# Second expert bias taken out of the per-expert product and added once per token tile through a transposed dense gate matrix

A Trainium2 kernel in raw Bass, reviewed for correctness before it was run.

## The reference

~~~python
import math
import jax
import jax.numpy as jnp
from jax import lax
import numpy as np
D_MODEL = 1024
BATCH = 1
SEQ = 512
DEPTH = 1
DEC_BATCH = 8
DEC_SEQ = 4
PAST_LEN = 512
PAGE_SIZE = 128
ATTN_W = D_MODEL // 2
POOL_W = D_MODEL - ATTN_W
HEAD_DIM = 64
QK_HEAD = 2 * HEAD_DIM
VAL_DIM = 2 * HEAD_DIM
N_HEADS = ATTN_W // VAL_DIM
QK_W = N_HEADS * QK_HEAD
POOL_WINDOWS = (2, 4, 8, 16)
N_POOL_GROUPS = len(POOL_WINDOWS)
POOL_GROUP_W = POOL_W // N_POOL_GROUPS
POOL_BUF = max(POOL_WINDOWS) - 1
IN_W = POOL_W + 2 * QK_W + N_HEADS * VAL_DIM
MIX_W = POOL_W + N_HEADS * VAL_DIM
N_EXPERTS = 32
TOP_K = 4
D_FF = D_MODEL
SWIGLU_LIMIT = 7.0
SWIGLU_ALPHA = 1.702
EXPERT_BLOCK = 128
Q_BLOCK = 128
RMS_EPS = 1e-6
NEG_INF = -1e30
kernel_name = 'hymba_pool_diffattn_moe_step'
def _rmsnorm(x, g):
    xf = x.astype(jnp.float32)
    y = xf * lax.rsqrt(jnp.mean(xf * xf, axis=-1, keepdims=True) + RMS_EPS)
    return (y * g.astype(jnp.float32)).astype(x.dtype)
def _pool_mix(u_ext, pos0, n_out, pool_w, pool_scale):
    B, L, _ = u_ext.shape
    ug = u_ext.astype(jnp.float32).reshape(B, L, N_POOL_GROUPS, POOL_GROUP_W)
    cs = jnp.cumsum(ug, axis=1)
    pos = (pos0 + jnp.arange(L)).astype(jnp.float32)
    diffs = []
    for g, w in enumerate(POOL_WINDOWS):
        c = cs[:, :, g]
        c_prev = jnp.pad(c, ((0, 0), (w, 0), (0, 0)))[:, :L]
        cnt = jnp.minimum(float(w), pos + 1.0)
        diffs.append((c - c_prev) / cnt[None, :, None] - ug[:, :, g])
    d = jnp.stack(diffs, axis=2)[:, L - n_out:]
    out = jnp.einsum('btgc,gce->btge', d.astype(pool_w.dtype), pool_w)
    return (out.reshape(B, n_out, POOL_W) * pool_scale).astype(u_ext.dtype)
def _diff_attn_block(q, qpos, k, v, kpos, slopes, lam):
    s = jnp.einsum('bqhcd,bkhcd->bhcqk', q, k, preferred_element_type=jnp.float32) * (HEAD_DIM ** -0.5)
    dist = (qpos[:, None] - kpos[None, :]).astype(jnp.float32)
    s = s - slopes[None, :, None, None, None] * dist
    s = jnp.where(dist >= 0.0, s, NEG_INF)
    p = jax.nn.softmax(s, axis=-1)
    a = p[:, :, 0] - lam * p[:, :, 1]
    return jnp.einsum('bhqk,bkhe->bqhe', a.astype(v.dtype), v, preferred_element_type=jnp.float32)
def _diff_attention(q, k, v, qpos, kpos, slopes, lam):
    B, T = q.shape[0], q.shape[1]
    qb = Q_BLOCK if T % Q_BLOCK == 0 else T
    nb = T // qb
    qs = q.reshape(B, nb, qb, N_HEADS, 2, HEAD_DIM).swapaxes(0, 1)
    ps = qpos.reshape(nb, qb)
    out = lax.map(lambda a: _diff_attn_block(a[0], a[1], k, v, kpos, slopes, lam), (qs, ps))
    return out.swapaxes(0, 1).reshape(B, T, N_HEADS, VAL_DIM)
def _moe(h, router_w, router_b, w1, b1, w2, b2):
    N, D = h.shape
    logits = jnp.matmul(h, router_w, preferred_element_type=jnp.float32) + router_b.astype(jnp.float32)
    top_v, top_e = lax.top_k(logits, TOP_K)
    gates = jax.nn.softmax(top_v, axis=-1)
    A = N * TOP_K
    e_flat = top_e.reshape(A)
    g_flat = gates.reshape(A)
    tok_flat = jnp.arange(A, dtype=jnp.int32) // TOP_K
    order = jnp.argsort(e_flat)
    e_sorted = e_flat[order]
    counts = jnp.bincount(e_flat, length=N_EXPERTS)
    padded = (counts + EXPERT_BLOCK - 1) // EXPERT_BLOCK * EXPERT_BLOCK
    starts = jnp.cumsum(counts) - counts
    pad_ends = jnp.cumsum(padded)
    pad_starts = pad_ends - padded
    dest = pad_starts[e_sorted] + jnp.arange(A, dtype=jnp.int32) - starts[e_sorted]
    n_blocks = -(-A // EXPERT_BLOCK) + N_EXPERTS
    P = n_blocks * EXPERT_BLOCK
    row_tok = jnp.full((P,), N, jnp.int32).at[dest].set(tok_flat[order])
    row_gate = jnp.zeros((P,), jnp.float32).at[dest].set(g_flat[order])
    block_e = jnp.minimum(jnp.searchsorted(pad_ends, jnp.arange(n_blocks, dtype=jnp.int32) * EXPERT_BLOCK, side='right'), N_EXPERTS - 1)
    h_pad = jnp.concatenate([h, jnp.zeros((1, D), h.dtype)], axis=0)
    xb = h_pad[row_tok].reshape(n_blocks, EXPERT_BLOCK, D)
    def expert_block(args):
        xe, e = args
        a = xe @ w1[e] + b1[e]
        glu = jnp.minimum(a[:, 0::2], SWIGLU_LIMIT)
        lin = jnp.clip(a[:, 1::2], -SWIGLU_LIMIT, SWIGLU_LIMIT)
        act = glu * jax.nn.sigmoid(SWIGLU_ALPHA * glu) * (lin + 1.0)
        return act @ w2[e] + b2[e]
    yb = lax.map(expert_block, (xb, block_e)).reshape(P, D)
    y = jnp.zeros((N + 1, D), jnp.float32).at[row_tok].add(yb.astype(jnp.float32) * row_gate[:, None])
    return y[:N].astype(h.dtype)
def _layer(x, pos0, pool_prefix, k_prefix, v_prefix, lambda_init,
           norm1_g, w_in, pool_w, pool_scale, lq1, lk1, lq2, lk2, subln_g,
           w_out, norm2_g, router_w, router_b, w1, b1, w2, b2):
    B, T, D = x.shape
    xn = _rmsnorm(x, norm1_g)
    z = xn @ w_in
    u = z[..., :POOL_W]
    q = z[..., POOL_W:POOL_W + QK_W].reshape(B, T, N_HEADS, 2, HEAD_DIM)
    k_new = z[..., POOL_W + QK_W:POOL_W + 2 * QK_W].reshape(B, T, N_HEADS, QK_HEAD)
    v_new = z[..., POOL_W + 2 * QK_W:].reshape(B, T, N_HEADS, VAL_DIM)
    u_ext = u if pool_prefix is None else jnp.concatenate([pool_prefix.astype(u.dtype), u], axis=1)
    pool_pos0 = pos0 - (u_ext.shape[1] - T)
    pool_out = _pool_mix(u_ext, pool_pos0, T, pool_w, pool_scale)
    new_pool = u_ext[:, u_ext.shape[1] - POOL_BUF:]
    k_all = k_new if k_prefix is None else jnp.concatenate([k_prefix.astype(k_new.dtype), k_new], axis=1)
    v_all = v_new if v_prefix is None else jnp.concatenate([v_prefix.astype(v_new.dtype), v_new], axis=1)
    Lk = k_all.shape[1]
    qpos = pos0 + jnp.arange(T, dtype=jnp.int32)
    kpos = jnp.arange(Lk, dtype=jnp.int32)
    slopes = jnp.exp2(-8.0 * (jnp.arange(N_HEADS, dtype=jnp.float32) + 1.0) / N_HEADS)
    f32 = jnp.float32
    lam = (jnp.exp(jnp.sum(lq1.astype(f32) * lk1.astype(f32)))
           - jnp.exp(jnp.sum(lq2.astype(f32) * lk2.astype(f32))) + lambda_init)
    o = _diff_attention(q, k_all.reshape(B, Lk, N_HEADS, 2, HEAD_DIM), v_all, qpos, kpos, slopes, lam)
    o = (_rmsnorm(o, subln_g) * (1.0 - lambda_init)).astype(x.dtype).reshape(B, T, N_HEADS * VAL_DIM)
    mix = jnp.concatenate([pool_out, o], axis=-1) @ w_out
    h = x + mix
    ff = _moe(_rmsnorm(h, norm2_g).reshape(B * T, D), router_w, router_b, w1, b1, w2, b2)
    h = h + ff.reshape(B, T, D)
    return h, new_pool, k_new, v_new
def setup_inputs(seed: int = 0) -> dict:
    key = jax.random.key(seed)
    ks = jax.random.split(key, 26)
    f32 = jnp.float32
    n_pages = PAST_LEN // PAGE_SIZE
    n_used = DEC_BATCH * n_pages
    n_phys = n_used + max(1, n_used // 4)
    def nrm(k, shape, s):
        return jax.random.normal(k, shape, f32) * s
    page_table = jax.random.permutation(ks[5], n_phys)[:n_used].reshape(DEC_BATCH, n_pages).astype(jnp.int32)
    return {
        'x_prompt': nrm(ks[0], (BATCH, SEQ, D_MODEL), 1.0),
        'x_sample': nrm(ks[1], (DEC_BATCH, DEC_SEQ, D_MODEL), 1.0),
        'state_pool': nrm(ks[2], (DEPTH, DEC_BATCH, POOL_BUF, POOL_W), 1.0),
        'cache_k': nrm(ks[3], (DEPTH, n_phys, PAGE_SIZE, N_HEADS, QK_HEAD), 1.0),
        'cache_v': nrm(ks[4], (DEPTH, n_phys, PAGE_SIZE, N_HEADS, VAL_DIM), 1.0),
        'page_table': page_table,
        'norm1_g': 1.0 + nrm(ks[6], (DEPTH, D_MODEL), 0.02),
        'w_in': nrm(ks[7], (DEPTH, D_MODEL, IN_W), D_MODEL ** -0.5),
        'pool_w': nrm(ks[8], (DEPTH, N_POOL_GROUPS, POOL_GROUP_W, POOL_GROUP_W), POOL_GROUP_W ** -0.5),
        'pool_scale': 1.0 + nrm(ks[9], (DEPTH, POOL_W), 0.1),
        'lambda_q1': nrm(ks[10], (DEPTH, HEAD_DIM), 0.1),
        'lambda_k1': nrm(ks[11], (DEPTH, HEAD_DIM), 0.1),
        'lambda_q2': nrm(ks[12], (DEPTH, HEAD_DIM), 0.1),
        'lambda_k2': nrm(ks[13], (DEPTH, HEAD_DIM), 0.1),
        'subln_g': 1.0 + nrm(ks[14], (DEPTH, VAL_DIM), 0.02),
        'w_out': nrm(ks[15], (DEPTH, MIX_W, D_MODEL), MIX_W ** -0.5),
        'norm2_g': 1.0 + nrm(ks[16], (DEPTH, D_MODEL), 0.02),
        'router_w': nrm(ks[17], (DEPTH, D_MODEL, N_EXPERTS), D_MODEL ** -0.5),
        'router_b': nrm(ks[18], (DEPTH, N_EXPERTS), 0.01),
        'w1': nrm(ks[19], (DEPTH, N_EXPERTS, D_MODEL, 2 * D_FF), D_MODEL ** -0.5),
        'b1': nrm(ks[20], (DEPTH, N_EXPERTS, 2 * D_FF), 0.01),
        'w2': nrm(ks[21], (DEPTH, N_EXPERTS, D_FF, D_MODEL), D_FF ** -0.5),
        'b2': nrm(ks[22], (DEPTH, N_EXPERTS, D_MODEL), 0.01),
        'normf_g': 1.0 + nrm(ks[23], (D_MODEL,), 0.02),
    }
def reference(x_prompt, x_sample, state_pool, cache_k, cache_v, page_table,
              norm1_g, w_in, pool_w, pool_scale, lambda_q1, lambda_k1, lambda_q2, lambda_k2,
              subln_g, w_out, norm2_g, router_w, router_b, w1, b1, w2, b2, normf_g):
    dec_batch, n_pages = page_table.shape
    past_len = n_pages * cache_k.shape[2]
    hp = x_prompt
    hs = x_sample
    pool_p, pool_s, kp_l, vp_l, ks_l, vs_l = [], [], [], [], [], []
    for l in range(DEPTH):
        lambda_init = 0.8 - 0.6 * math.exp(-0.3 * l)
        params = (norm1_g[l], w_in[l], pool_w[l], pool_scale[l], lambda_q1[l], lambda_k1[l],
                  lambda_q2[l], lambda_k2[l], subln_g[l], w_out[l], norm2_g[l],
                  router_w[l], router_b[l], w1[l], b1[l], w2[l], b2[l])
        hp, pp, kp, vp = _layer(hp, 0, None, None, None, lambda_init, *params)
        k_past = cache_k[l][page_table].reshape(dec_batch, past_len, N_HEADS, QK_HEAD)
        v_past = cache_v[l][page_table].reshape(dec_batch, past_len, N_HEADS, VAL_DIM)
        hs, ps, kss, vss = _layer(hs, past_len, state_pool[l], k_past, v_past, lambda_init, *params)
        pool_p.append(pp)
        pool_s.append(ps)
        kp_l.append(kp)
        vp_l.append(vp)
        ks_l.append(kss)
        vs_l.append(vss)
    y_prompt = _rmsnorm(hp, normf_g)
    y_sample = _rmsnorm(hs, normf_g)
    return (y_prompt, y_sample, jnp.stack(pool_p), jnp.stack(pool_s), jnp.stack(kp_l), jnp.stack(vp_l), jnp.stack(ks_l), jnp.stack(vs_l))
_drawn_inputs = setup_inputs
def setup_inputs(seed=0):
    import zlib
    import numpy as np
    out = dict(_drawn_inputs(seed))
    spreads = {}
    factors = {'lambda_q1': 3.948, 'b1': 8.0, 'b2': 8.0, 'normf_g': 2.903}
    for name, (base, spread) in spreads.items():
        noise = np.random.default_rng([zlib.crc32(name.encode()), seed]).standard_normal(out[name].shape)
        drawn = base * np.exp(spread * noise) if base else spread * noise
        out[name] = jnp.asarray(drawn.astype(out[name].dtype))
    for name, factor in factors.items():
        out[name] = (out[name] * factor).astype(out[name].dtype)
    return out
~~~

## The kernel before

This version passed the check below.

Parts that the change does not touch are left out, as marked.

~~~python
import math
from contextlib import ExitStack
import numpy as np
import concourse.bass as bass
from concourse import mybir
ALU = mybir.AluOpType
ACT = mybir.ActivationFunctionType
F32 = mybir.dt.float32
F32R = mybir.dt.float32r
I32 = mybir.dt.int32
U32 = mybir.dt.uint32
AX = mybir.AxisListType.X
P = 128
D = 1024
SEQ = 512
NB = 8
NS = 4
NTOK = SEQ + NB * NS
TILES = [(0, 128), (128, 128), (256, 128), (384, 128), (512, 32)]
NT = len(TILES)
H = 4
HD = 64
PAST = 512
PAGES = 4
POOLW = 512
BUF = 15
P_STEP = 5 * 64 + 32
NE = 32
TOPK = 4
KT = D // P
EPS = 1e-6
LAMBDA_INIT = 0.2
LIMIT = 7.0
GATED_TOP = 7.0 / (1.0 + math.exp(-1.702 * 7.0))
WINDOWS = (2, 4, 8, 16)
SLOPES = [2.0 ** (-8.0 * (h + 1) / H) for h in range(H)]
MASKED = 1e34
RAW, RAW_OWN, RING = 6, 4, 4
CH = 2048
W1C, W2C = 8, 4
PER = W1C + W2C
PRO = 12
TABLE = NE + 3
SPARE = NE + 2
UNUSED = 65536.0
A_V, A_QT, A_KT, A_DIST = 0, 2560, 4736, 6912
A_KN, A_BAND, A_US = 8000, 10560, 12352
A_XN, A_SQ1 = 8000, 9024
A_P, A_A, A_AT, A_ON, A_SQ = 8000, 10048, 11072, 12096, 12608
A_S, A_PT = 10240, 11328
A_H, A_XG, A_OH = 0, 5120, 6144
A_ACT, A_L, A_RAW = 7168, 8192, 9216
A_G2, A_H2T, A_SQ2, A_RW = 8192, 6144, 9216, 5120
A_RT, A_TRI, A_CUM = 5376, 5888, 10240
A_LAM, A_GSUB = 12864, 13120
ARENA = 13312
FINAL = (4, 0, 1, 2, 3)
SLOT_H = (0, 1, 3, 4, 2)
C_ID, C_IOTA = 0, 128
C_TOK = C_IOTA + 640
C_NEGM, C_M0, C_M1, C_SLOPE = C_TOK + 5, C_TOK + 6, C_TOK + 7, C_TOK + 8
C_EYE = C_TOK + 9
C_EPS = C_EYE + NE
NCONST = C_EPS + 1
# ... lines 65 to 111 left out
UNITS = units()
HI_AT = [min(i for i, u in enumerate(UNITS) if u[0] == c) + (2 if c < 7 else -1) for c in range(8)]
LAST_UNIT = [max(i for i, u in enumerate(UNITS) if u[0] == c) + 1 for c in range(8)]
def build(nc, a):
# ... lines 116 to 119 left out
    h2_dram = nc.dram_tensor("h2_rows", [NTOK, D], F32).ap()
    y_dram = nc.dram_tensor("expert_rows", [NTOK * TOPK, D], F32).ap()
    with ExitStack() as ctx:
        def sb(name, shape, dt=F32):
            return ctx.enter_context(nc.sbuf_tensor(name, shape, dt))
        def sem(name):
            return ctx.enter_context(nc.semaphore(name))
        raw = sb("raw", [P, RAW_OWN, CH])
        hi = sb("hi", [P, RING, CH], F32R)
        lo = sb("lo", [P, RING, CH], F32R)
        t_hi = sb("t_hi", [P, KT, 640], F32R)
        t_lo = sb("t_lo", [P, KT, 640], F32R)
        ar = sb("arena", [P, ARENA])
        bias_r = sb("bias_r", [P, 3 * D], F32R)
        sel_w1 = sb("sel_w1", [P, P], F32R)
        sel_w2 = sb("sel_w2", [P, P], F32R)
        cst = sb("cst", [P, NCONST])
        st = sb("stats", [P, 64])
        psc = sb("psc", [P, 4])
        pt = sb("pt", [1, NB * PAGES], I32)
        top = sb("top", [P, 8])
        topi = sb("topi", [P, 8], U32)
        topf = sb("topf", [P, 4])
        gate = sb("gate", [P, NT, 4])
        rank = sb("rank", [P, NT, TABLE])
        vals = sb("vals", [P, NT, TABLE, 2])
        rank_c = sb("rank_c", [P, NT])
        unused = sb("unused", [P, 2])
# ... lines 148 to 152 left out
        ps = ctx.enter_context(nc.psum_tensor("ps", [P, 8, 512], F32))
# ... lines 154 to 196 left out
        eps = cst[:, C_EPS:C_EPS + 1]
        choices = [A(A_XG, 4 * D), A(A_XG + 4 * D, 4 * D)]
        choices += [y[:, i:i + 2, :].rearrange("p s n -> p (s n)").bitcast(F32) for y, i in ((hi, 0), (hi, 2), (lo, 0))]
        def y_fin(t):
            return raw[:, t // 2, D * (t % 2):D * (t % 2) + D]
        B_NEW, B_SS, B_SV, B_OT = 4, 5, 6, 7
        def sample_cols(y, t):
            return y[:, 4:8, 512 + 16 * t:528 + 16 * t].rearrange("p h (b q) -> p h b q", q=NS)
        def every_32(src):
            return src.rearrange("p h (b x) -> p h b x", x=32)[:, :, :, 0:NS]
        x_hi, x_lo = t_hi[:, :, 0:P], t_lo[:, :, 0:P]
        first_hi, first_lo = t_hi[:, :, 2 * P:3 * P], t_lo[:, :, 2 * P:3 * P]
        act_hi, act_lo = t_hi[:, :, P:2 * P], t_lo[:, :, P:2 * P]
        neglam = st[:, 0:1]
        s_x = [sem(f"x_loaded{i}") for i in range(2)]
        s_cst = sem("constants_loaded")
        s_g1 = sem("g1_loaded")
        s_late = sem("pool_inputs_loaded")
        s_raw = [sem(f"raw_loaded{i}") for i in range(RAW)]
        s_hi, s_lo = sem("hi_done"), sem("lo_done")
        s_pad, s_ss, s_rt, s_xn, s_tp = sem("pads_zeroed"), sem("squares_summed"), sem("root_done"), sem("xn_done"), sem("xn_transposed")
        s_th, s_tl = sem("xt_hi_done"), sem("xt_lo_done")
        s_dve, s_act_c, s_pool_c = sem("dve_chain"), sem("act_chain"), sem("pool_chain")
        s_bh, s_lam, s_lame = sem("bias_rounded"), sem("lambda_dots"), sem("lambda_exps")
        s_z, s_ze = sem("z_unit_done"), sem("z_unit_out")
# ... lines 222 to 238 left out
        s_xt, s_xh, s_xl = sem("rows_transposed"), sem("rows_hi"), sem("rows_lo")
        s_bs = sem("bias_selector")
        s_pc = sem("chunk_multiplied")
        s_s, s_l, s_ac = sem("glu_times_sigmoid"), sem("lin_clamped"), sem("act_done")
        s_b1 = sem("lin_bias_raised")
        s_at, s_ah, s_al = sem("act_transposed"), sem("act_hi_done"), sem("act_lo_done")
        s_ye, s_sca = sem("y_out"), sem("rows_scattered")
        s_fy = [sem(f"choices_loaded{i}") for i in range(NT)]
        s_gf, s_fs, s_fr, s_fo = sem("gf_loaded"), sem("final_squares"), sem("final_root"), sem("final_done")
        s_out, s_outp, s_ust = sem("outputs_stored"), sem("caches_stored"), sem("u_stored")
        s_fd = sem("final_done_on_vector")
        s_fc, s_fk, s_fn = sem("final_reciprocal"), sem("gated_sum_chain"), sem("final_normalised")
        s_carry = sem("carries_waits")
        block = ctx.enter_context(nc.Block())
        def first(m):
            return PRO + W1C + PER * (m - 1)
        def second(m):
            return PRO + W1C + PER * m + W1C
        EXTRA = PRO + PER * NE
        assert EXTRA % RAW == 0 and EXTRA % RING == 0 and PRO % RAW == 0
        def slot_count(g, off):
            return g * 2, off
        def pro_slot(g):
            return 2 if g >= 2 and g % 2 == 0 else 0
        def pro_loads(g):
# ... lines 264 to 289 left out
        def _(sp):
# ... lines 291 to 296 left out
            def load_pro(g):
# ... lines 298 to 303 left out
                src = w_in[:, :, 256 * g:256 * g + 256] if g < 8 else w_out[:, :, 256 * (g - 8):256 * (g - 8) + 256]
                sp.dma_start(raw[:, pro_slot(g), :].rearrange("p (k n) -> p k n", k=KT), src).then_inc(s_raw[pro_slot(g)], 16)
            load_x(0)
            sp.dma_start(g1, a["norm1_g"].to_broadcast([P, D])).then_inc(s_g1, 16)
            load_x(1)
            sp.dma_start(cst[:], a["c_misc"]).then_inc(s_g1, 16)
# ... lines 310 to 318 left out
            for i, n in enumerate(("lambda_q1", "lambda_k1", "lambda_q2", "lambda_k2")):
                sp.dma_start(lamv[:, i * HD:(i + 1) * HD], a[n].to_broadcast([P, HD])).then_inc(s_cst, 16)
            sp.dma_start(gsub, a["subln_g"].to_broadcast([P, P])).then_inc(s_cst, 16)
            with nc.allow_non_contiguous_dma("512 words"):
                sp.dma_start(psc[:], a["pool_scale"][0].rearrange("(g p) -> p g", p=P)).then_inc(s_cst, 16)
# ... lines 324 to 387 left out
            for j in range(W2C):
                sp.wait_ge(s_lo, tail.number(j) - RAW + 1)
                load_expert(tail, j, NE - 1, j, True)
            sp.wait_ge(s_tab, 3)
# ... lines 392 to 401 left out
            sp.wait_ge(s_sca, 16 * NE)
            sp.dma_start(raw[:, 3, 0:D], a["normf_g"].rearrange("(a n) -> a n", a=1).to_broadcast([P, D])).then_inc(s_gf, 16)
            y_rows = y_dram.rearrange("(t k) d -> t (k d)", k=TOPK)
            for t in FINAL:
# ... lines 406 to 411 left out
                    sp.wait_ge(s_fo, p + 1)
                else:
                    sp.wait_ge(s_fd, p - 2)
                dst, o = y_out[t]
                sp.dma_start(dst[o:o + n, :], y_fin(t)[0:n, :]).then_inc(s_out, 16)
            sp.wait_ge(s_out, 16 * NT)
            sp.wait_ge(s_outp, 16 * 5)
        @block.gpsimd
        def _(pool):
            pool.memset(t_hi[:, :, NTOK:640].bitcast(F32), 0.0)
            pool.memset(t_lo[:, :, NTOK:640].bitcast(F32), 0.0)
            pool.memset(gate[:], 0.0)
            pool.memset(bias_r[:].bitcast(F32), 0.0)
            pool.memset(rank[:], -1.0)
            pool.memset(vals[:], 0.0).then_inc(s_pad, 1)
            pool.wait_ge(s_cst, 16 * 13)
            lin_bias = ar[0:2 * NE, 0:2 * D].rearrange("p (n two) -> p two n", two=2)[:, 1, :]
            pool.tensor_scalar(lin_bias, lin_bias, 1.0, None, ALU.add).then_inc(s_b1, 1)
            pool.wait_ge(s_bh, 2)
            pool.memset(v_nat[:, 4, :], 0.0).then_inc(s_vz, 1)
            pool.wait_ge(s_ze, LAST_UNIT[1])
            pool.dma_start(a["new_pool_prompt"][0, 0], u_nat[P - BUF:P, 3, :]).then_inc(s_ust, 16)
            pool.dma_start(a["new_pool_sample"][0, :, BUF - NS:BUF, :], u_smp[0:32, :]).then_inc(s_ust, 16)
            pool.dma_start(a["new_pool_sample"][0, :, 0:BUF - NS, :], a["state_pool"][0, :, NS:BUF, :]).then_inc(s_outp, 16)
            def store(nat, prompt, sample):
# ... lines 437 to 450 left out
            def reload_x(t, signal):
                src, r = x_in[t]
                n = TILES[t][1]
                pool.dma_start(h_res[0:n, SLOT_H[t], :], src[r:r + n, :]).then_inc(signal, 16)
            reload_x(0, s_xr[0])
            reload_x(1, s_xr[0])
# ... lines 457 to 459 left out
            reload_x(3, s_xr[1])
            pool.dma_start(g2, a["norm2_g"].to_broadcast([P, D])).then_inc(s_late2, 16)
            pool.dma_start(rbias, a["router_b"].to_broadcast([P, NE])).then_inc(s_late2, 16)
            pool.dma_start(ar[:, A_TRI:A_TRI + 2 * P], a["c_tri"]).then_inc(s_late2, 16)
            pool.dma_start(rw, a["router_w"][0].rearrange("(k p) e -> p k e", p=P)).then_inc(s_late2, 16)
# ... lines 465 to 488 left out
            def gather(m, column, chain, before):
# ... lines 490 to 501 left out
                pool.indirect_dma_start(out=xg, out_offset=None, in_=h2_dram,
                                        in_offset=bass.IndirectOffsetOnAxis(ap=rows, axis=0),
                                        bounds_check=NTOK - 1, oob_is_err=False).then_inc(s_gat, 16)
            def scatter(m, column, chain):
                if not isinstance(m, int) or m > 0:
# ... lines 507 to 542 left out
        def _(act_e):
# ... lines 544 to 677 left out
            def norm2_sums(t):
                n = TILES[t][1]
                act_e.wait_ge(s_he, 4 * t + 4)
                act_e.activation(sq2[0:n, :], h_res[0:n, SLOT_H[t], :], ACT.Square, accum_out=st[0:n, 36 + t:37 + t]).then_inc(s_n2, 1)
                act_e.wait_ge(s_n2, t + 1)
                act_e.activation(st[0:n, 36 + t:37 + t], st[0:n, 36 + t:37 + t], ACT.Sqrt, scale=1.0 / D, bias=eps[0:n]).then_inc(s_r2, 1)
            def h2_out(t):
                n = TILES[t][1]
# ... lines 686 to 688 left out
                src = ps[:, 0:2, :].rearrange("p b (k c) -> p (b k) c", c=P)[:, :, 0:n]
                act_e.activation(h2_t[:, t % 2, :].rearrange("p (k c) -> p k c", c=P)[:, :, 0:n], src, ACT.Copy).then_inc(s_h2e, 1)
            norm2_sums(0)
            norm2_sums(1)
# ... lines 693 to 714 left out
            def rows_hi(m, src_sem, done, dst):
                act_e.wait_ge(src_sem, m + 1)
                src = ps[:, 6:8, :].rearrange("p b (k c) -> p (b k) c", c=P)
                act_e.activation(dst, src, ACT.Copy).then_inc(done, 1)
            def selector(dst, e):
                return act_e.activation(dst[:], cst[:, bass.ds(C_EYE + e, 1)].to_broadcast([P, P]), ACT.Copy)
            def gated(m, half, w1_done):
# ... lines 722 to 729 left out
            def y_out(m, done, lin_read):
                act_e.wait_ge(s_pc, done)
                act_e.wait_ge(s_ac, lin_read)
                if not isinstance(m, int) or m > 0:
                    act_e.wait_ge(s_sca, m * 16)
                act_e.activation(y_sb, ps[:, 4:6, :].rearrange("p b n -> p (b n)"), ACT.Copy).then_inc(s_ye, 1)
            act_e.wait_ge(s_w, 20)
            for j in range(RING):
                split_hi(start.raw_slot(j), start.slot(j), start.loaded(j))
            rows_hi(0, s_xt, s_xh, first_hi)
            selector(sel_w1, 0).then_inc(s_bs, 1)
            act_e.activation(st[:, 62:63], eps, ACT.Gelu_apprx_sigmoid)
            for j in range(RING, W1C):
# ... lines 743 to 747 left out
                expert_hi(head, j)
            gated(0, 0, W1C)
            gated(0, 1, W1C)
            expert_hi(head, 3)
            def body(n, j0=0):
                ck = Chunks(PRO + W1C, n)
                before_act = 6 if j0 == 4 else 4
                for j in range(j0, before_act):
                    expert_hi(ck, j)
                    if j == 2:
                        y_out(n - 1, ck.number(0) - PRO, n * 2 + 2)
                rows_hi(n, s_at, s_ah, act_hi)
                selector(sel_w1, n + 1)
                selector(sel_w2, n).then_inc(s_bs, 1)
                for j in range(before_act, PER - 1):
                    expert_hi(ck, j)
                gated(n + 1, 0, ck.number(W1C) - PRO)
                gated(n + 1, 1, ck.number(W1C) - PRO)
                expert_hi(ck, PER - 1)
                rows_hi(n + 2, s_xt, s_xh, x_hi)
            body(0, 4)
            with act_e.Fori(1, NE - 1) as n:
                body(n)
            tail = Chunks(PRO + W1C + PER * (NE - 1), 0)
            for j in range(3):
                expert_hi(tail, j)
            y_out(NE - 2, tail.number(0) - PRO, 2 * NE)
            rows_hi(NE - 1, s_at, s_ah, act_hi)
            selector(sel_w2, NE - 1).then_inc(s_bs, 1)
            expert_hi(tail, 3)
            y_out(NE - 1, PER * NE, 2 * NE)
            act_e.wait_ge(s_tab, 3)
            def further(e, r, i):
                ck = Chunks(EXTRA, i)
                rows_hi(i + (NE + 1), s_xt, s_xh, x_hi)
                selector(sel_w1, e)
                selector(sel_w2, e).then_inc(s_bs, 1)
                for j in range(W1C):
                    expert_hi(ck, j)
                gated(i + NE, 0, ck.number(W1C) - PRO)
                gated(i + NE, 1, ck.number(W1C) - PRO)
                rows_hi(i + NE, s_at, s_ah, act_hi)
                for j in range(W1C, PER):
                    expert_hi(ck, j)
                y_out(i + NE, ck.number(PER) - PRO, i * 2 + (2 * NE + 2))
                act_e.wait_ge(s_sca, i * 16 + 16 * (NE + 1))
                act_e.sem_inc(s_carry, 1)
            further_blocks(act_e, further)
            def normalised(p):
                t = FINAL[p]
                n = TILES[t][1]
                act_e.wait_ge(s_fc, p + 1)
                act_e.activation(y_fin(t)[0:n, :], h_res[0:n, SLOT_H[t], :], ACT.Copy, scale=st[0:n, 50 + t:51 + t]).then_inc(s_fn, 1)
            for p, t in enumerate(FINAL):
                n = TILES[t][1]
                act_e.wait_ge(s_fs, p + 1)
                act_e.activation(raw[0:n, 3, D:2 * D], h_res[0:n, SLOT_H[t], :], ACT.Square, accum_out=st[0:n, 50 + t:51 + t]).then_inc(s_fr, 1)
                act_e.wait_ge(s_fr, 2 * p + 1)
                act_e.activation(st[0:n, 50 + t:51 + t], st[0:n, 50 + t:51 + t], ACT.Sqrt, scale=1.0 / D, bias=eps[0:n]).then_inc(s_fr, 1)
                if 1 <= p < 4:
                    normalised(p - 1)
        @block.vector
        def _(v):
# ... lines 811 to 815 left out
            def split_lo(slot_raw, slot, hi_done):
                v.wait_ge(s_hi, hi_done)
                v.tensor_tensor(lo[:, slot, :], raw_at(slot_raw), hi[:, slot, :].bitcast(F32), ALU.subtract).then_inc(s_lo, 1)
            def pro_lo(g):
                split_lo(pro_slot(g), g % RING, g + 1)
            def norm1_rows(t):
# ... lines 822 to 826 left out
                v.scalar_tensor_tensor(out=xn[t % 2][0:n, :], in0=x_buf[0:n, t % 2, :], scalar=st[0:n, 2 + t:3 + t], in1=g1[0:n, :],
                                       op0=ALU.mult, op1=ALU.mult).then_inc(s_xn, 1)
            v.wait_ge(s_g1, 32)
            norm1_rows(0)
            for t, (_, n) in enumerate(TILES):
# ... lines 832 to 836 left out
                src = ps[:, 2 * (t % 2):2 * (t % 2) + 2, :].rearrange("p b (k c) -> p (b k) c", c=P)[:, :, 0:n]
                v.tensor_tensor(t_lo[:, :, P * t:P * t + n], src, t_hi[:, :, P * t:P * t + n].bitcast(F32), ALU.subtract).then_inc(s_tl, 1)
                if t == 3:
                    pro_lo(1)
# ... lines 841 to 844 left out
            v.scalar_tensor_tensor(out=bias_r[0:2 * NE], in0=bias_r[0:2 * NE].bitcast(F32), scalar=cst[0:2 * NE, C_NEGM:C_NEGM + 1],
                                   in1=ar[0:2 * NE, 0:3 * D], op0=ALU.mult, op1=ALU.add).then_inc(s_bh, 1)
            lv = lamv.rearrange("p (a b n) -> p a b n", a=2, b=2)
            link(v.tensor_tensor(lv[:, :, 0, :], lv[:, :, 0, :], lv[:, :, 1, :], ALU.mult))
            v.tensor_reduce(st[:, 14:16], lv[:, :, 0, :], AX, ALU.add).then_inc(s_lam, 1)
            pro_lo(4)
            v.wait_ge(s_lame, 1)
# ... lines 852 to 867 left out
            for g in range(4):
# ... lines 869 to 872 left out
                v.scalar_tensor_tensor(out=t_lo[:, g, 512:544], in0=ps[:, b + 1, 0:32], scalar=psc[:, g:g + 1],
                                       in1=t_hi[:, g, 512:544].bitcast(F32), op0=ALU.mult, op1=ALU.subtract).then_inc(s_pl, 1)
            def o_squares(i):
                if i > 0:
# ... lines 877 to 955 left out
            def sample_softmax(t):
# ... lines 957 to 959 left out
                link(v.scalar_tensor_tensor(out=s_smp[:, t, 512:544], in0=dist_s[:, 512 + 32 * t:544 + 32 * t], scalar=cst[:, C_SLOPE:C_SLOPE + 1],
                                            in1=ps[:, B_NEW, 32 * t:32 * t + 32], op0=ALU.mult, op1=ALU.add))
                v.tensor_reduce(st[:, 32 + t:33 + t], s_smp[:, t, :], AX, ALU.max, negate=True).then_inc(s_smx, 1)
                v.wait_ge(s_se, t + 1)
                link(v.reciprocal(st[:, 34 + t:35 + t], st[:, 34 + t:35 + t]))
                link(v.tensor_tensor(st[:, 34 + t:35 + t], st[:, 34 + t:35 + t], st[:, 18:19], ALU.mult))
                v.tensor_scalar(s_smp[:, t, :], s_smp[:, t, :], st[:, 34 + t:35 + t], None, ALU.mult).then_inc(s_sa, 1)
            def sample_weights(t):
                v.wait_ge(s_ptr, t + 1)
# ... lines 969 to 975 left out
                for k in range(4):
                    v.tensor_tensor(p_t[t][:, k, :].rearrange("p (x q) -> p x q", q=NS), p_t[t][:, k, :].rearrange("p (x q) -> p x q", q=NS), w[:, k, :, 1, :], ALU.add)
                v.tensor_tensor(pn, pn, wn[:, :, 1, :], ALU.add).then_inc(s_pe, 1)
            def residual(t, chunks=range(4)):
                n = TILES[t][1]
                v.wait_ge(s_xr[t // 2], 16 if t == 4 else 32)
                for c in chunks:
                    i = 4 * t + c
                    v.wait_ge(s_w, i + 1)
                    dst = h_res[0:n, SLOT_H[t], 256 * c:256 * c + 256]
                    v.tensor_tensor(dst, ps[0:n, 2 + i % 2, 0:256], dst, ALU.add).then_inc(s_he, 1)
            def norm2(t):
                n = TILES[t][1]
# ... lines 989 to 993 left out
                v.scalar_tensor_tensor(out=h2[0:n, t % 2, :], in0=h_res[0:n, SLOT_H[t], :], scalar=st[0:n, 36 + t:37 + t], in1=g2[0:n, :],
                                       op0=ALU.mult, op1=ALU.mult).then_inc(s_h2, 1)
            def choose(t):
                n = TILES[t][1]
                v.wait_ge(s_lg, t + 1)
                if t >= 1:
                    v.wait_ge(s_ge, t)
                v.tensor_tensor(lgt[0:n], ps[0:n, 4 + t % 2, 0:NE], rbias[0:n], ALU.add).then_inc(s_lge, 1)
                v.wait_ge(s_lge, t + 1)
                link(v.max(top[0:n], lgt[0:n]))
                v.tensor_scalar(st[0:n, 44:45], top[0:n, 0:1], -1.0, None, ALU.mult).then_inc(s_gm, 1)
                link(v.max_index(topi[0:n], top[0:n], lgt[0:n]))
                link(v.tensor_copy(topf[0:n], topi[0:n, 0:4]))
                link(v.tensor_tensor(oh4[0:n], iota[0:n, 0:NE].unsqueeze(1).to_broadcast([n, 4, NE]),
                                     topf[0:n].unsqueeze(2).to_broadcast([n, 4, NE]), ALU.is_equal))
                link(v.tensor_reduce(sel[0:n, t, :], oh4[0:n].rearrange("p k e -> p e k"), AX, ALU.add))
                v.tensor_tensor(before[:, t + 1, :], before[:, t, :], sel[:, t, :], ALU.add).then_inc(s_cum, 1)
                link(v.tensor_tensor(kv4[0:n], oh4[0:n], iota[0:n, 0:4].unsqueeze(2).to_broadcast([n, 4, NE]), ALU.mult))
                link(v.tensor_reduce(vals[0:n, t, 0:NE, 1], kv4[0:n].rearrange("p k e -> p e k"), AX, ALU.add))
                link(v.tensor_scalar(topf[0:n, 0:1], cst[0:n, C_TOK + t:C_TOK + t + 1], 4.0, 1.0, ALU.mult, ALU.add))
                v.tensor_scalar(vals[0:n, t, 0:NE, 1], vals[0:n, t, 0:NE, 1], topf[0:n, 0:1], None, ALU.add)
                link(v.tensor_scalar(vals[0:n, t, 0:NE, 0], ones[0:n, 0:NE], cst[0:n, C_TOK + t:C_TOK + t + 1], None, ALU.add))
                v.wait_ge(s_ge, t + 1)
                link(v.reciprocal(st[0:n, 46:47], st[0:n, 45:46]))
                v.tensor_scalar(gate[0:n, t, :], gate[0:n, t, :], st[0:n, 46:47], None, ALU.mult).then_inc(s_sel, 1)
            sample_softmax(0)
            o_lo(3)
            residual(0)
            for g in range(4, 8):
                page_t(g)
            sample_softmax(1)
            residual(1)
            sample_weights(0)
            start = Chunks(PRO, 0)
            v.wait_ge(s_late2, 64)
            v.memset(before[:, 0, :], 0.0)
            link(v.memset(sel, 0.0))
# ... lines 1031 to 1058 left out
            link(v.scalar_tensor_tensor(out=ranks, in0=ps[:, 0, 0:NT * NE].rearrange("p (t e) -> p t e", e=NE), scalar=1.0, in1=sel[:], op0=ALU.add, op1=ALU.mult))
            v.tensor_scalar(ranks, ranks, -1.0, None, ALU.add).then_inc(s_tab, 1)
            v.tensor_copy(cnt[0:1, 0:NE], ps[0:1, 0, NT * NE:(NT + 1) * NE]).then_inc(s_tab, 1)
            link(v.tensor_reduce(cntf[0:1, 0:1], ps[0:1, 0, NT * NE:(NT + 1) * NE], AX, ALU.max))
# ... lines 1063 to 1066 left out
            def indices(m, column, link_at):
                v.wait_ge(s_ix, m + 1)
                v.tensor_scalar(unused[:], ps[:, 6, 0:2], 0.0, UNUSED, ALU.is_equal, ALU.mult).then_inc(s_dve, 1)
                v.wait_ge(s_dve, link_at + 1)
                v.scalar_tensor_tensor(out=idx[:, bass.ds(column, 1), :].rearrange("p a b -> p (a b)"), in0=ps[:, 6, 0:2], scalar=-1.0, in1=unused[:],
                                       op0=ALU.add, op1=ALU.add).then_inc(s_ixe, 1)
            def rows_lo(m, hi_sem, done, dst, dst_hi):
                v.wait_ge(hi_sem, m + 1)
                src = ps[:, 6:8, :].rearrange("p b (k c) -> p (b k) c", c=P)
                v.tensor_tensor(dst, src, dst_hi.bitcast(F32), ALU.subtract).then_inc(done, 1)
            def clamp(m, half, w1_done, stored):
                cols = slice(512 * half, 512 * half + 512)
# ... lines 1079 to 1085 left out
            def gate_lin(m, half):
# ... lines 1087 to 1089 left out
                v.scalar_tensor_tensor(out=act[:, cols], in0=act[:, cols], scalar=GATED_TOP, in1=lin[:, cols],
                                       op0=ALU.min, op1=ALU.mult).then_inc(s_ac, 1)
            def gating(m, w1_done, stored=None):
                clamp(m, 1, w1_done, stored)
                clamp(m, 0, w1_done, None)
# ... lines 1095 to 1099 left out
            v.tensor_tensor(onehot, iota[:, 0:P].unsqueeze(1).to_broadcast([P, NT, P]),
                            rank[:, :, 0:1].to_broadcast([P, NT, P]), ALU.is_equal).then_inc(s_ohd, 1)
            indices(0, 0, base)
            expert_lo(start, 0)
# ... lines 1104 to 1142 left out
                ck = Chunks(EXTRA, i)
                indices(i + (NE + 2), SPARE, i + after)
                rows_lo(i + (NE + 1), s_xh, s_xl, x_lo, x_hi)
                for j in range(W1C):
                    expert_lo(ck, j)
                gating(i + NE, ck.number(W1C) - PRO, i * 16 + 16 * NE)
                rows_lo(i + NE, s_ah, s_al, act_lo, act_hi)
                for j in range(W1C, PER):
                    expert_lo(ck, j)
                v.wait_ge(s_sca, i * 16 + 16 * (NE + 1))
                v.sem_inc(s_carry, 1)
            further_blocks(v, further)
            def gated_sum(p):
                t = FINAL[p]
                n = TILES[t][1]
                v.wait_ge(s_fy[t], 16)
                rows = choices[t].rearrange("p (k d) -> p k d", k=TOPK)
                h = h_res[0:n, SLOT_H[t], :]
                for k in range(TOPK):
                    e = v.scalar_tensor_tensor(out=h, in0=rows[0:n, k, :], scalar=gate[0:n, t, k:k + 1], in1=h, op0=ALU.mult, op1=ALU.add)
                    if k < TOPK - 1:
                        e.then_inc(s_fk, 1)
                        v.wait_ge(s_fk, 3 * p + k + 1)
                e.then_inc(s_fs, 1)
            gated_sum(0)
            for p, t in enumerate(FINAL):
                n = TILES[t][1]
                if p + 1 < NT:
                    gated_sum(p + 1)
                v.wait_ge(s_fr, 2 * p + 2)
                v.reciprocal(st[0:n, 50 + t:51 + t], st[0:n, 50 + t:51 + t]).then_inc(s_fc, 1)
                if p >= 3:
                    v.wait_ge(s_fc, p + 1)
                    v.wait_ge(s_gf, 16)
                    v.scalar_tensor_tensor(out=y_fin(t)[0:n, :], in0=h_res[0:n, SLOT_H[t], :], scalar=st[0:n, 50 + t:51 + t],
                                           in1=raw[0:n, 3, 0:D], op0=ALU.mult, op1=ALU.mult).then_inc(s_fd, 1)
        @block.tensor
        def _(pe):
            pe.wait_ge(s_g1, 32)
            def x_transposed(t):
# ... lines 1183 to 1188 left out
                last.then_inc(s_tp, 1)
            def three(out, lhs, rhs, start, stop):
                for q, (l, r) in enumerate(((lhs[0], rhs[0]), (lhs[0], rhs[1]), (lhs[1], rhs[0]))):
                    last = pe.matmul(out, l, r, start=start and q == 0, stop=stop and q == 2)
# ... lines 1193 to 1229 left out
            def diff(g):
# ... lines 1231 to 1239 left out
                pe.matmul(ps[:, b + 1, 0:32], state[0:NB * BUF, ch], sband[0:NB * BUF, g, 0, :], start=True, stop=False)
                pe.matmul(ps[:, b + 1, 0:32], u_smp[0:32, ch], sband[0:32, g, 1, :], start=False, stop=True).then_inc(s_d, 1)
            def linear(g):
                pe.wait_ge(s_de, g + 1)
# ... lines 1244 to 1422 left out
            def index_product(m):
# ... lines 1424 to 1426 left out
                last.then_inc(s_ix, 1)
            def row_transposes(tiles, wait, value, done):
                pe.wait_ge(wait, value)
                for k in range(KT):
                    last = pe.transpose(ps[:, 6 + k // 4, P * (k % 4):P * (k % 4) + P], tiles[:, k, :], ident)
                last.then_inc(done, 1)
            def x_transposes(m, gathered):
                if not isinstance(m, int) or m > 0:
                    pe.wait_ge(s_xl, m)
                row_transposes(xg.rearrange("p (k c) -> p k c", c=P), s_gat, gathered * 16, s_xt)
            def act_transposes(m):
                row_transposes(act.rearrange("p (c k) -> p k c", k=KT), s_ac, m * 2 + 2, s_at)
            def expert_chunk(ck, j, lhs, k, banks, first_k, bias):
                pe.wait_ge(s_lo, ck.number(j + 1))
                tiles = 4 // banks
                base_bank = 0 if banks == 4 else 4
                for kk in range(tiles):
                    row = tiles * k + kk
                    for q, (l, r) in enumerate(((0, hi), (0, lo), (1, hi))):
                        for b in range(banks):
                            at = 512 * (banks * kk + b)
                            last = pe.matmul(ps[:, base_bank + b, :], lhs[l][:, row, :], r[:, ck.slot(j), at:at + 512],
                                             start=first_k and kk == 0 and q == 0, stop=False)
                if bias is not None:
                    pick, col = bias
                    for b in range(banks):
                        last = pe.matmul(ps[:, base_bank + b, :], pick[:], bias_r[:, col + 512 * b:col + 512 * b + 512], start=False, stop=True)
                last.then_inc(s_pc, 1)
            def w1(ck, j, m, selected, rows_ready, rows=(x_hi, x_lo)):
                if j == 0:
                    pe.wait_ge(s_xl, rows_ready)
                    if not isinstance(m, int) or m > 0:
                        pe.wait_ge(s_l, m * 2)
                        pe.wait_ge(s_s, m * 2)
                if j == W1C - 1:
                    pe.wait_ge(s_bs, selected)
                expert_chunk(ck, j, rows, j, 4, j == 0, (sel_w1, 0) if j == W1C - 1 else None)
            def w2(ck, j, m, selected):
                k = j % 4
                if k == 0:
                    pe.wait_ge(s_al, m + 1)
                    if not isinstance(m, int) or m > 0:
                        pe.wait_ge(s_ye, m)
                if k == W2C - 1:
                    pe.wait_ge(s_bs, selected)
                expert_chunk(ck, j, (act_hi, act_lo), k, 2, k == 0, (sel_w2, 2 * D) if k == W2C - 1 else None)
            index_product(0)
            pe.wait_ge(s_ixe, 1)
            x_transposes(0, 1)
            start = Chunks(PRO, 0)
            for j in range(W1C):
                if j == 6:
                    pe.wait_ge(s_ixe, 2)
                    x_transposes(1, 2)
                w1(start, j, 0, 1, 1, (first_hi, first_lo))
                if j == 0:
                    index_product(1)
            def body(n):
                ck = Chunks(PRO + W1C, n)
                for j in range(W1C):
                    if j == 2:
                        if isinstance(n, int):
                            pe.wait_ge(s_ixe, 3)
                        act_transposes(n)
                    if j == 4:
                        pe.wait_ge(s_al, n + 1)
                        index_product(n + 3)
                    if j == 6:
                        pe.wait_ge(s_ixe, n + 4)
                        x_transposes(n + 2, n + 3)
                    w1(ck, j, n + 1, n + 2, n + 2)
                for j in range(W1C, PER):
                    w2(ck, j, n, n + 2)
            pe.wait_ge(s_xl, 2)
            index_product(2)
            body(0)
            with pe.Fori(1, NE - 1) as n:
                body(n)
            tail = Chunks(PRO + W1C + PER * (NE - 1), 0)
            pe.wait_ge(s_xl, NE + 1)
            act_transposes(NE - 1)
            for j in range(W2C):
                w2(tail, j, NE - 1, NE + 1)
            def further(e, r, i):
                ck = Chunks(EXTRA, i)
                index_product(i + (NE + 2))
                pe.wait_ge(s_ixe, i + (NE + 3))
                x_transposes(i + (NE + 1), i + (NE + 3))
                for j in range(W1C):
                    w1(ck, j, i + NE, i + (NE + 2), i + (NE + 2))
                act_transposes(i + NE)
                for j in range(W1C, PER):
                    w2(ck, j, i + NE, i + (NE + 2))
                pe.wait_ge(s_sca, i * 16 + 16 * (NE + 1))
                pe.sem_inc(s_carry, 1)
            further_blocks(pe, further)
_OUTS = [
    ("y_prompt", (1, SEQ, D)), ("y_sample", (NB, NS, D)),
    ("new_pool_prompt", (1, 1, BUF, POOLW)), ("new_pool_sample", (1, NB, BUF, POOLW)),
    ("new_k_prompt", (1, 1, SEQ, H, P)), ("new_v_prompt", (1, 1, SEQ, H, P)),
    ("new_k_sample", (1, NB, NS, H, P)), ("new_v_sample", (1, NB, NS, H, P)),
]
def program(nc, shapes):
    aps = {n: nc.dram_tensor(n, s, mybir.dt.from_np(t), kind="ExternalInput").ap() for n, (s, t) in shapes.items()}
    for n, s in _OUTS:
        aps[n] = nc.dram_tensor("out_" + n, s, F32, kind="ExternalOutput").ap()
    build(nc, aps)
def kernel(**inputs):
    import concourse.bacc as bacc
# ... lines 1536 to 1543 left out
~~~

## The change

The second MoE bias was added inside every expert block by a selector matmul, which cost a selector build on ScalarE and two matmuls per expert. The change builds a dense gate matrix per token tile during routing. After all experts it transposes that matrix, splits it into high and low parts, and multiplies it once with the split b2 rows in `bias_r`. The product is added to the residual rows before the gated sum of the expert outputs, so the expert blocks no longer need `sel_w2`.

~~~diff
--- before.py
+++ after.py
@@ -131,9 +131,9 @@
         t_lo = sb("t_lo", [P, KT, 640], F32R)
         ar = sb("arena", [P, ARENA])
         bias_r = sb("bias_r", [P, 3 * D], F32R)
         sel_w1 = sb("sel_w1", [P, P], F32R)
-        sel_w2 = sb("sel_w2", [P, P], F32R)
+        dense = sb("dense_gates", [P, NT, NE])
         cst = sb("cst", [P, NCONST])
         st = sb("stats", [P, 64])
         psc = sb("psc", [P, 4])
         pt = sb("pt", [1, NB * PAGES], I32)
@@ -205,8 +205,10 @@
         def every_32(src):
             return src.rearrange("p h (b x) -> p h b x", x=32)[:, :, :, 0:NS]
         x_hi, x_lo = t_hi[:, :, 0:P], t_lo[:, :, 0:P]
         first_hi, first_lo = t_hi[:, :, 2 * P:3 * P], t_lo[:, :, 2 * P:3 * P]
+        dense_twice = raw[:, 2, D:D + 2 * NT * NE].rearrange("p (t a e) -> p t a e", t=NT, a=2)
+        gates_hi, gates_lo = t_hi[:, 0:NT, P:2 * P], t_lo[:, 0:NT, P:2 * P]
         act_hi, act_lo = t_hi[:, :, P:2 * P], t_lo[:, :, P:2 * P]
         neglam = st[:, 0:1]
         s_x = [sem(f"x_loaded{i}") for i in range(2)]
         s_cst = sem("constants_loaded")
@@ -247,8 +249,10 @@
         s_gf, s_fs, s_fr, s_fo = sem("gf_loaded"), sem("final_squares"), sem("final_root"), sem("final_done")
         s_out, s_outp, s_ust = sem("outputs_stored"), sem("caches_stored"), sem("u_stored")
         s_fd = sem("final_done_on_vector")
         s_fc, s_fk, s_fn = sem("final_reciprocal"), sem("gated_sum_chain"), sem("final_normalised")
+        s_dg, s_gt, s_gth, s_gtl = sem("dense_gates"), sem("gates_transposed"), sem("gates_hi"), sem("gates_lo")
+        s_w2b, s_w2a = sem("w2_bias_sum"), sem("w2_bias_added")
         s_carry = sem("carries_waits")
         block = ctx.enter_context(nc.Block())
         def first(m):
             return PRO + W1C + PER * (m - 1)
@@ -420,8 +424,9 @@
         def _(pool):
             pool.memset(t_hi[:, :, NTOK:640].bitcast(F32), 0.0)
             pool.memset(t_lo[:, :, NTOK:640].bitcast(F32), 0.0)
             pool.memset(gate[:], 0.0)
+            pool.memset(dense[:], 0.0)
             pool.memset(bias_r[:].bitcast(F32), 0.0)
             pool.memset(rank[:], -1.0)
             pool.memset(vals[:], 0.0).then_inc(s_pad, 1)
             pool.wait_ge(s_cst, 16 * 13)
@@ -756,10 +761,9 @@
                     expert_hi(ck, j)
                     if j == 2:
                         y_out(n - 1, ck.number(0) - PRO, n * 2 + 2)
                 rows_hi(n, s_at, s_ah, act_hi)
-                selector(sel_w1, n + 1)
-                selector(sel_w2, n).then_inc(s_bs, 1)
+                selector(sel_w1, n + 1).then_inc(s_bs, 1)
                 for j in range(before_act, PER - 1):
                     expert_hi(ck, j)
                 gated(n + 1, 0, ck.number(W1C) - PRO)
                 gated(n + 1, 1, ck.number(W1C) - PRO)
@@ -772,17 +776,15 @@
             for j in range(3):
                 expert_hi(tail, j)
             y_out(NE - 2, tail.number(0) - PRO, 2 * NE)
             rows_hi(NE - 1, s_at, s_ah, act_hi)
-            selector(sel_w2, NE - 1).then_inc(s_bs, 1)
             expert_hi(tail, 3)
             y_out(NE - 1, PER * NE, 2 * NE)
             act_e.wait_ge(s_tab, 3)
             def further(e, r, i):
                 ck = Chunks(EXTRA, i)
                 rows_hi(i + (NE + 1), s_xt, s_xh, x_hi)
-                selector(sel_w1, e)
-                selector(sel_w2, e).then_inc(s_bs, 1)
+                selector(sel_w1, e).then_inc(s_bs, 1)
                 for j in range(W1C):
                     expert_hi(ck, j)
                 gated(i + NE, 0, ck.number(W1C) - PRO)
                 gated(i + NE, 1, ck.number(W1C) - PRO)
@@ -792,8 +794,10 @@
                 y_out(i + NE, ck.number(PER) - PRO, i * 2 + (2 * NE + 2))
                 act_e.wait_ge(s_sca, i * 16 + 16 * (NE + 1))
                 act_e.sem_inc(s_carry, 1)
             further_blocks(act_e, further)
+            act_e.wait_ge(s_gt, 1)
+            act_e.activation(gates_hi[0:2 * NE], ps[0:2 * NE, 6:8, :].rearrange("p b (k c) -> p (b k) c", c=P)[:, 0:NT, :], ACT.Copy).then_inc(s_gth, 1)
             def normalised(p):
                 t = FINAL[p]
                 n = TILES[t][1]
                 act_e.wait_ge(s_fc, p + 1)
@@ -1014,9 +1018,11 @@
                 v.tensor_scalar(vals[0:n, t, 0:NE, 1], vals[0:n, t, 0:NE, 1], topf[0:n, 0:1], None, ALU.add)
                 link(v.tensor_scalar(vals[0:n, t, 0:NE, 0], ones[0:n, 0:NE], cst[0:n, C_TOK + t:C_TOK + t + 1], None, ALU.add))
                 v.wait_ge(s_ge, t + 1)
                 link(v.reciprocal(st[0:n, 46:47], st[0:n, 45:46]))
-                v.tensor_scalar(gate[0:n, t, :], gate[0:n, t, :], st[0:n, 46:47], None, ALU.mult).then_inc(s_sel, 1)
+                link(v.tensor_scalar(gate[0:n, t, :], gate[0:n, t, :], st[0:n, 46:47], None, ALU.mult))
+                link(v.tensor_tensor(kv4[0:n], oh4[0:n], gate[0:n, t, :].unsqueeze(2).to_broadcast([n, 4, NE]), ALU.mult))
+                v.tensor_reduce(dense[0:n, t, :], kv4[0:n].rearrange("p k e -> p e k"), AX, ALU.add).then_inc(s_sel, 1)
             sample_softmax(0)
             o_lo(3)
             residual(0)
             for g in range(4, 8):
@@ -1151,12 +1157,25 @@
                     expert_lo(ck, j)
                 v.wait_ge(s_sca, i * 16 + 16 * (NE + 1))
                 v.sem_inc(s_carry, 1)
             further_blocks(v, further)
+            v.wait_ge(s_sel, NT)
+            for copy in range(2):
+                last = v.tensor_copy(dense_twice[:, :, copy, :], dense[:])
+            last.then_inc(s_dg, 1)
+            v.wait_ge(s_gth, 1)
+            v.tensor_tensor(gates_lo[0:2 * NE], ps[0:2 * NE, 6:8, :].rearrange("p b (k c) -> p (b k) c", c=P)[:, 0:NT, :],
+                            gates_hi[0:2 * NE].bitcast(F32), ALU.subtract).then_inc(s_gtl, 1)
+            for p, t in enumerate(FINAL):
+                n = TILES[t][1]
+                v.wait_ge(s_w2b, p + 1)
+                v.tensor_tensor(h_res[0:n, SLOT_H[t], :], ps[0:n, 2 * (p % 2):2 * (p % 2) + 2, :].rearrange("p b n -> p (b n)"),
+                                h_res[0:n, SLOT_H[t], :], ALU.add).then_inc(s_w2a, 1)
             def gated_sum(p):
                 t = FINAL[p]
                 n = TILES[t][1]
                 v.wait_ge(s_fy[t], 16)
+                v.wait_ge(s_w2a, p + 1)
                 rows = choices[t].rearrange("p (k d) -> p k d", k=TOPK)
                 h = h_res[0:n, SLOT_H[t], :]
                 for k in range(TOPK):
                     e = v.scalar_tensor_tensor(out=h, in0=rows[0:n, k, :], scalar=gate[0:n, t, k:k + 1], in1=h, op0=ALU.mult, op1=ALU.add)
@@ -1435,9 +1454,9 @@
                     pe.wait_ge(s_xl, m)
                 row_transposes(xg.rearrange("p (k c) -> p k c", c=P), s_gat, gathered * 16, s_xt)
             def act_transposes(m):
                 row_transposes(act.rearrange("p (c k) -> p k c", k=KT), s_ac, m * 2 + 2, s_at)
-            def expert_chunk(ck, j, lhs, k, banks, first_k, bias):
+            def expert_chunk(ck, j, lhs, k, banks, first_k, bias, last_k=False):
                 pe.wait_ge(s_lo, ck.number(j + 1))
                 tiles = 4 // banks
                 base_bank = 0 if banks == 4 else 4
                 for kk in range(tiles):
@@ -1445,9 +1464,9 @@
                     for q, (l, r) in enumerate(((0, hi), (0, lo), (1, hi))):
                         for b in range(banks):
                             at = 512 * (banks * kk + b)
                             last = pe.matmul(ps[:, base_bank + b, :], lhs[l][:, row, :], r[:, ck.slot(j), at:at + 512],
-                                             start=first_k and kk == 0 and q == 0, stop=False)
+                                             start=first_k and kk == 0 and q == 0, stop=last_k and kk == tiles - 1 and q == 2)
                 if bias is not None:
                     pick, col = bias
                     for b in range(banks):
                         last = pe.matmul(ps[:, base_bank + b, :], pick[:], bias_r[:, col + 512 * b:col + 512 * b + 512], start=False, stop=True)
@@ -1460,17 +1479,15 @@
                         pe.wait_ge(s_s, m * 2)
                 if j == W1C - 1:
                     pe.wait_ge(s_bs, selected)
                 expert_chunk(ck, j, rows, j, 4, j == 0, (sel_w1, 0) if j == W1C - 1 else None)
-            def w2(ck, j, m, selected):
+            def w2(ck, j, m):
                 k = j % 4
                 if k == 0:
                     pe.wait_ge(s_al, m + 1)
                     if not isinstance(m, int) or m > 0:
                         pe.wait_ge(s_ye, m)
-                if k == W2C - 1:
-                    pe.wait_ge(s_bs, selected)
-                expert_chunk(ck, j, (act_hi, act_lo), k, 2, k == 0, (sel_w2, 2 * D) if k == W2C - 1 else None)
+                expert_chunk(ck, j, (act_hi, act_lo), k, 2, k == 0, None, k == W2C - 1)
             index_product(0)
             pe.wait_ge(s_ixe, 1)
             x_transposes(0, 1)
             start = Chunks(PRO, 0)
@@ -1495,9 +1512,9 @@
                         pe.wait_ge(s_ixe, n + 4)
                         x_transposes(n + 2, n + 3)
                     w1(ck, j, n + 1, n + 2, n + 2)
                 for j in range(W1C, PER):
-                    w2(ck, j, n, n + 2)
+                    w2(ck, j, n)
             pe.wait_ge(s_xl, 2)
             index_product(2)
             body(0)
             with pe.Fori(1, NE - 1) as n:
@@ -1505,22 +1522,34 @@
             tail = Chunks(PRO + W1C + PER * (NE - 1), 0)
             pe.wait_ge(s_xl, NE + 1)
             act_transposes(NE - 1)
             for j in range(W2C):
-                w2(tail, j, NE - 1, NE + 1)
+                w2(tail, j, NE - 1)
             def further(e, r, i):
                 ck = Chunks(EXTRA, i)
                 index_product(i + (NE + 2))
                 pe.wait_ge(s_ixe, i + (NE + 3))
                 x_transposes(i + (NE + 1), i + (NE + 3))
                 for j in range(W1C):
-                    w1(ck, j, i + NE, i + (NE + 2), i + (NE + 2))
+                    w1(ck, j, i + NE, i + (NE + 1), i + (NE + 2))
                 act_transposes(i + NE)
                 for j in range(W1C, PER):
-                    w2(ck, j, i + NE, i + (NE + 2))
+                    w2(ck, j, i + NE)
                 pe.wait_ge(s_sca, i * 16 + 16 * (NE + 1))
                 pe.sem_inc(s_carry, 1)
             further_blocks(pe, further)
+            pe.wait_ge(s_dg, 1)
+            for t, (r, n) in enumerate(TILES):
+                last = pe.transpose(ps[0:2 * NE, 6 + t // 4, P * (t % 4):P * (t % 4) + n], dense_twice[0:n, t, :, :].rearrange("p a e -> p (a e)"), ident[0:n, 0:n])
+            last.then_inc(s_gt, 1)
+            pe.wait_ge(s_gtl, 1)
+            for p, t in enumerate(FINAL):
+                if p >= 2:
+                    pe.wait_ge(s_w2a, p - 1)
+                for b in range(2):
+                    pe.matmul(ps[:, 2 * (p % 2) + b, :], gates_hi[:, t, :], bias_r[:, 2 * D + 512 * b:2 * D + 512 * b + 512], start=True, stop=False)
+                    last = pe.matmul(ps[:, 2 * (p % 2) + b, :], gates_lo[:, t, :], bias_r[:, 2 * D + 512 * b:2 * D + 512 * b + 512], start=False, stop=True)
+                last.then_inc(s_w2b, 1)
 _OUTS = [
     ("y_prompt", (1, SEQ, D)), ("y_sample", (NB, NS, D)),
     ("new_pool_prompt", (1, 1, BUF, POOLW)), ("new_pool_sample", (1, NB, BUF, POOLW)),
     ("new_k_prompt", (1, 1, SEQ, H, P)), ("new_v_prompt", (1, 1, SEQ, H, P)),
~~~

## The check

The check is the build for the chip, then a run in the instruction-level simulator with its race detector on. The run must end, and the outputs must be finite and agree with the reference within bounds. The ways it can end:

A. it passes
B. a data race: two accesses to the same memory (SBUF, PSUM or DRAM) that nothing orders, a PSUM bank conflict among them
C. a semaphore race: a wait that different increments can meet, or an increment or clear that is not ordered with a wait and can change what the wait sees
D. deadlock or hang: instructions wait on each other for ever, whether the build finds the cycle, the simulator stops, or the run times out
E. NaN or inf turns up in an output or on the way
F. wrong values: finite, but they differ from the reference by more than the check allows
G. a read of memory that was never written or still holds another tile's data, or an access out of bounds
H. the build refuses the kernel: no space, an operand or instruction that the hardware rules do not allow, or a check of the builder such as low-precision accumulation
I. the chip stops the program with an error

## The review, before the run

**Algebra.** The sum over k of gate·(y+b2) equals the sum of gate·y plus dense@b2.
- `kv4 = oh4 * gate`, reduced over k, gives `dense[token, e]`.
- Each step is linked: the gate scaling, then kv4, then the reduce that increments `s_sel`.
- `bias_r` uses 2·NE rows. The `C_NEGM` step points to rounded rows in 0–31 and remainders in 32–63. Two copies of the gates, transposed to rows a·32+e, match that layout.
- The `+1.0` on the linear bias touches columns 0:2D only, so b2 at 2D:3D is plain.

**`s_bs` counts.**
- The start gives 1. Body n raises it to n+2 on `sel_w1`, and `w1` waits for n+2.
- Bodies 0..30 end at 32. The tail no longer increments, so further block i makes it 33+i. `w1` now waits `i + (NE + 1)` = 33+i.
- `w2` no longer reads a selector, so dropping its wait is right.

**Closing the w2 group.** With two banks and two tiles, `stop=last_k and kk == tiles - 1 and q == 2` closes each bank on its last matmul. `last.then_inc(s_pc, 1)` still lands on the final one.

**`dense_twice` in raw slot 2.**
- It covers columns 1024:1344. `y_fin(4)` uses 0:1024 of that slot; normf and the square scratch are in slot 3.
- The last static user of slot 2 is chunk 392 (392 % 6 = 2). VectorE waits `s_hi` for that chunk before its own read, and writes the gates only later.

**`gates_hi` and `gates_lo` over the act split.** ACT writes after `s_gt`, which PE raises after its last `w2`. VectorE writes after `s_gth`. PE waits `s_gtl`, which also orders ACT's write.

**Banks 6 and 7.** The last readers are `rows_hi`, `rows_lo` and `indices`. VectorE's part precedes `s_dg` in its own order, and `rows_lo` had waited for ACT.

**Banks 0–3.** The last GLU reads precede `s_ac`, which PE waited on in `act_transposes`. In the new loop p=2 waits `s_w2a` ≥ 1, p=3 waits 2 and p=4 waits 3, so each pair has been read before it is rewritten.

**Deadlock.** The chain is `s_dg` → `s_gt` → `s_gth` → `s_gtl` → `s_w2b`/`s_w2a`, with no cycle. VectorE finishes all five adds before `gated_sum`, and ACT copies the gates before it waits on `s_fs`.

**Stale data.**
- Tile 4 writes only 32 columns of its block in bank 7, but ACT copies 128. The other 96 hold the previous act transpose, which is finite.
- They feed only output rows 32 and up, and the add reads `ps[0:n]`. The PSUM page of the Trainium skill says `first_mm` clears bits, not data. The existing packed transposes already rely on that.
- Partitions 64–127 of the gate operands are old finite act values against `bias_r` rows that the memset leaves at zero.

**Uninitialised reads.** `dense` is zeroed by Pool before the `s_pad` increment, as `gate` and `vals` are.

**Routing scratch.** The longer life of `oh4` and `kv4` ends at `s_sel`, which VectorE passes before `indices(0, ...)`, so the first gather into that area comes later. The ten extra `link` steps matter only if `base` were a literal; it is presumably counted.

**Numerics.** Gates are split high and low, and the bias rows carry both parts, so all four products are present.

**Space (least trusted place).** `dense` takes 640 bytes against 512 for `sel_w2`, or +128 per partition. The visible tensors before the change sum to about 211,750 of roughly 212,992 usable bytes, with a few small ones out of view. It is tight, but 128 bytes should fit. Putting the 1,280-byte duplicate into `raw` avoids the larger cost. The name `dense_gates` is used for both a tensor and a semaphore, which are different kinds of object.

Chances: A 81%, B 4%, C 1%, D 2%, E 1%, F 3%, G 2%, H 5%, I 1%.
Forecast: A

## The result

The version failed with a data race.

~~~text
RaceCondition: Single-core race (core 0)
WRITE(raw) without proper synchronization with prior op READ(raw) which is DVE instruction #1033, but this WRITE is only synchronized with DVE instructions through #1032.
Prior Instruction I-3037 : DVE TensorTensor wait:S[hi_done]>=393 out=[dt.float32r@lo_set:[[8192, 128], [1, 2048]]] in=[dt.float32@raw_set+4096:[[8192, 128], [1, 2048]], dt.float32@hi_set:[[8192, 128], [1, 2048]]] op=AluOpType.subtract  update:S[lo_done]++1
Current Instruction I-3196 : DVE TensorCopy wait:S[selected]>=5 out=[dt.float32@raw_set+5120:[[8192, 128], [64, 5], [1, 32]]] in=[dt.float32@dense_gates_set:[[160, 128], [1, 160]]] 
~~~

## The repair

A later version passed the same check. Against the failing version:

~~~diff
--- before.py
+++ after.py
@@ -1153,18 +1153,19 @@
                     expert_lo(ck, j)
                 gating(i + NE, ck.number(W1C) - PRO, i * 16 + 16 * NE)
                 rows_lo(i + NE, s_ah, s_al, act_lo, act_hi)
                 for j in range(W1C, PER):
                     expert_lo(ck, j)
                 v.wait_ge(s_sca, i * 16 + 16 * (NE + 1))
                 v.sem_inc(s_carry, 1)
             further_blocks(v, further)
             v.wait_ge(s_sel, NT)
+            v.wait_ge(s_lo, PRO + PER * NE)
             for copy in range(2):
                 last = v.tensor_copy(dense_twice[:, :, copy, :], dense[:])
             last.then_inc(s_dg, 1)
             v.wait_ge(s_gth, 1)
             v.tensor_tensor(gates_lo[0:2 * NE], ps[0:2 * NE, 6:8, :].rearrange("p b (k c) -> p (b k) c", c=P)[:, 0:NT, :],
                             gates_hi[0:2 * NE].bitcast(F32), ALU.subtract).then_inc(s_gtl, 1)
             for p, t in enumerate(FINAL):
                 n = TILES[t][1]
                 v.wait_ge(s_w2b, p + 1)
~~~

## Why

**The fault.** `dense_twice` is a view of `raw[:, 2, D:D + 2 * NT * NE]`, so VectorE now writes into a weight slot that it read earlier. The new lines are `v.wait_ge(s_sel, NT)` followed by `v.tensor_copy(dense_twice[:, :, copy, :], dense[:])`. No wait there covers the end of the earlier read.

**The numbers in the message.**
- A row of `raw` holds `RAW_OWN * CH` = 4·2048 = 8192 elements, which is the stride shown.
- Offset 4096 is slot 2. Offset 5120 is slot 2, column 1024, which is `D`, so the write is the first copy (`copy` = 0).
- The prior read waits for `hi_done` ≥ 393, and `split_lo` subtracts into `lo`. It is the low split of chunk 392.
- The static chunks number `PRO + PER * NE` = 12 + 12·32 = 396. The tail begins at 12 + 8 + 12·31 = 392, so this read belongs to the tail's first chunk, and 392 % 6 = 2 is its slot.

**What orders the two.** Both instructions run on VectorE. For two such instructions the checker counts the earlier one as finished only when a wait or an explicit drain shows it.
- The copy waits for `selected` ≥ 5, and `choose` raised that before any expert block. It says nothing about chunk 392.
- The later low splits wait on `s_hi`, which reports ScalarE's work, not VectorE's low split of chunk 392.
- PE does wait on `s_lo` for that chunk, but its result goes on through `s_pc` to ScalarE's `y_out` and the scatter. One visible path back to VectorE is `s_sca`, then SP's loads of the choices, then `v.wait_ge(s_fy[t], 16)`; another ends in `v.wait_ge(s_gth, 1)`. Both waits come after the new copies, the first of them in `gated_sum`.

VectorE is therefore known to be finished only through #1032, and the read is #1033. A printed path gives the 1032. It is `pe.wait_ge(s_xl, NE + 1)` before `act_transposes(NE - 1)`, whose result ScalarE waits for in `rows_hi(NE - 1, ...)` before it rounds chunk 395. VectorE's lines here are left out, so the printed code does not show which instruction #1032 is.

Before the change, the code visible after `further_blocks` began with `gated_sum`. There VectorE waited on `s_fy` before it touched anything.

**The repair.** One line does it: `v.wait_ge(s_lo, PRO + PER * NE)`. `s_lo` rises by one as each low split completes. At 396 all static splits are finished, chunk 392 among them, and both copies come after the wait. This is a real ordering and a cure, not a way to quiet the check. The semaphore never has to rise further for the wait to be met. The repair contains nothing else.

**Not settled.**
- If a further block runs, the first one's chunks 398 and 404 also use slot 2. The wait for 396 does not cover that, but `v.wait_ge(s_sca, i * 16 + 16 * (NE + 1))` at the end of `further` should. The message names chunk 392 as the unsynchronised reader, which suggests that no further block ran here.
- The failing run stopped at its first error, so it says nothing about the code after it. The passing repaired version does.

## On a chip

Harm on a chip looks unlikely, though no chip run is shown. The Vector engine page of the Trainium skill describes stale same-engine reads after a write with nothing between, and says that one intervening Vector instruction removes them; here a write follows a read, with the tail's remaining low splits in between on an in-order engine. So probably only the checker objects, but the page gives no guarantee for a write after a read.

## The review in hindsight

The review found the right buffer, slot and chunk, and then closed the point too early: "VectorE waits `s_hi` for that chunk before its own read, and writes the gates only later." It took program order on VectorE as proof that the read had finished. `s_hi` orders ScalarE's rounding before the read; it does not order the read before the write.

The note on banks 6 and 7 is a different case, and its conclusion holds: PE is the writer there, and it had waited on `s_xl`, `s_al` and `s_ixe`, which VectorE's readers of those banks raise, and then on `s_dg`, which a later VectorE instruction raises.

The code showed otherwise before any run. In many printed places it does not rely on VectorE's own order for dependent steps: `choose` raises `s_lge` and then waits for it, the final loop, from p = 3, waits on `s_fc` after its own `reciprocal`, and many steps go through `link`. Asking which wait before the copies implies `s_lo` ≥ 393 finds none in the printed lines unless a further block runs: the wait in front of the copies is `v.wait_ge(s_sel, NT)`, and `s_sel` is finished long before.

The review gave the race 4% and named space as the least trusted place, although the new alias of `raw` was the one reuse whose last reader had no completion wait.

## What to carry to other kernels

When a change places a new tensor in the bytes of an old one, find the last reader on each engine and then, for each, the wait before the new write that proves this reader complete. For compute instructions off the tensor engine, being earlier on the same engine is no such proof for the race detector; a wait on the reader's own completion semaphore, at a value that counts that reader, is. When new work goes in front of an existing first wait, check what that wait had been covering for everything behind it.
